# A change to a kernel

A Trainium2 kernel in Tile. Each change is traced through the code before it is run; then its result is given, and at the end why.

## The inputs

From the reference program:

~~~python
D_MODEL = 1024
BATCH = 1
SEQ = 512
DEPTH = 1
N_MEM = 256
GDN_HEADS = 8
GDN_DK = 128
GDN_DV = 128
GDN_KW = GDN_HEADS * GDN_DK
GDN_VW = GDN_HEADS * GDN_DV
SHORT_CONV = 4
CHUNK = 64
CONV_CH = D_MODEL
CONV_WIDTH = 31
XATTN_HEADS = 4
XATTN_HD = D_MODEL // XATTN_HEADS
D_FF = 2816
QKV_W = 2 * GDN_KW + GDN_VW
IN_SIZES = (QKV_W, GDN_VW, GDN_HEADS, GDN_HEADS, 2 * CONV_CH, 2 * D_MODEL)
IN_WIDTH = QKV_W + GDN_VW + 2 * GDN_HEADS + 2 * CONV_CH + 2 * D_MODEL
DN_ALPHA = (2 * DEPTH) ** 0.25
DN_BETA = (8 * DEPTH) ** -0.25
LN_EPS = 1e-5
RMS_EPS = 1e-6
kernel_name = "hybrid_gdn_conformer_deepnorm_block"
_first_inputs = setup_inputs
_narrow_inputs = setup_inputs
~~~

The reference program's inputs, by name, type and shape:

~~~text
x: float32 [1, 512, 1024]
mem: float32 [1, 256, 1024]
ffn1_wg: float32 [1, 1024, 2816]
ffn1_wu: float32 [1, 1024, 2816]
ffn1_wd: float32 [1, 2816, 1024]
ln1_g: float32 [1, 1024]
ln1_b: float32 [1, 1024]
w_in: float32 [1, 1024, 8208]
gdn_conv_qkv: float32 [1, 4, 3072]
gdn_a_log: float32 [1, 8]
gdn_dt_bias: float32 [1, 8]
gdn_norm_g: float32 [1, 128]
w_gdn_out: float32 [1, 1024, 1024]
conv_dw_w: float32 [1, 31, 1024]
conv_dw_b: float32 [1, 1024]
conv_ln_g: float32 [1, 1024]
conv_ln_b: float32 [1, 1024]
w_conv_out: float32 [1, 1024, 1024]
b_conv_out: float32 [1, 1024]
w_mix_out: float32 [1, 1024, 1024]
ln2_g: float32 [1, 1024]
ln2_b: float32 [1, 1024]
w_xq: float32 [1, 1024, 1024]
w_xkv: float32 [1, 1024, 2048]
w_xo: float32 [1, 1024, 1024]
ln3_g: float32 [1, 1024]
ln3_b: float32 [1, 1024]
ffn2_wg: float32 [1, 1024, 2816]
ffn2_wu: float32 [1, 1024, 2816]
ffn2_wd: float32 [1, 2816, 1024]
ln4_g: float32 [1, 1024]
ln4_b: float32 [1, 1024]
~~~

## The kernel

This version passes the check below. Parts that the changes do not touch are left out, as marked.

~~~python
from contextlib import ExitStack, contextmanager
import numpy as np
import concourse.bass as bass
import concourse.tile as tile
from concourse import mybir
F32 = mybir.dt.float32
F32R = mybir.dt.float32r
AF = mybir.ActivationFunctionType
ALU = mybir.AluOpType
AX = mybir.AxisListType
PSUM = bass.MemoryType.PSUM
DRAM = bass.MemoryType.DRAM
P = 128
SEQ = 512
D = 1024
KT = D // P
NT = SEQ // P
DFF = 2816
FT = DFF // P
TH = SEQ // 2
LEAD = 4
NMEM = 256
HEADS = 8
XH = 4
CW = 31
PAD = CW - 1
CPAGE = 544
NCHK = SEQ // P
LATE = 20000
TAPS = (5, 0.53, 4)
LAG = 3
PACE = dict(d=(6, 6), k=(6.6, 1.6, 4.6, 2.8), i=(37.5, 2, 3, 2, 2.3, 2, 2.5), b=(7.8, 1.25), s=(3.2, 2.1, 2.2, 1.8, 2.4, 2.1, 2.2, 1.5, 1.5, 3), q=(8, 5.5), v=(7.2,))
SLIP = 0
PAIRS = (2, 1)
GLU = 8 - sum(PAIRS)
WB = 4
BANKS = dict(prep=2, inv=1, scan=1)
LN_EPS = 1e-5
RMS_EPS = 1e-6
ALPHA = 2.0 ** 0.25
C_SC = 0
C_DW = C_SC + 96
C_DWB = C_DW + 8 * CW
C_BCO = C_DWB + 8
C_CLG = C_BCO + 8
C_CLB = C_CLG + 8
C_GNG = C_CLB + 8
C_ALOG = C_GNG + 1
C_DTB = C_ALOG + 8
NPAR = C_DTB + 8
K_ID, K_U, K_V, K_ONE = [i * P for i in range(4)]
NCON = 4 * P
def bc(ap, shape):
    return ap.broadcast_to(shape)
def paced(steps, waits):
    for _, w in zip(steps, waits, strict=True):
        yield w
class Agenda:
    def __init__(self):
        self.now, self.jobs = 0, []
    def start(self, chain):
        self._go([self.now, chain])
    def _go(self, job):
        w = next(job[1], None)
        if w is not None:
            job[0] += w
            self.jobs.append(job)
    def step(self):
        due = [j for j in self.jobs if j[0] <= self.now]
        for j in sorted(due, key=lambda j: j[0]):
            self.jobs.remove(j)
            j[0] = max(j[0], self.now - SLIP)
            self._go(j)
    def finish(self):
        while self.jobs:
            self.now = max(self.now, min(j[0] for j in self.jobs))
            self.step()
class Trail:
    def __init__(self, kn):
        self.kn, self.steps = kn, []
    def __getattr__(self, op):
        def go(*args, **kw):
            ins = getattr(self.kn.nc.vector, op)(*args, **kw)
            if self.kn.agenda:
                self.steps.append((self.kn.agenda.now, ins.ins))
            return ins
        return go
    def behind(self, ins, lag):
        agenda = self.kn.agenda
        if not agenda:
            return
        while len(self.steps) > 1 and self.steps[1][0] <= agenda.now - lag:
            self.steps.pop(0)
        if self.steps and self.steps[0][0] <= agenda.now - lag:
            self.kn.tc.add_manual_dep(ins.ins, self.steps[0][1].name, mybir.DependencyInfo(
                mybir.DependencyClass.NoSync, mybir.DependencyReason.DATA), reason="behind")
class Weights:
    def __init__(self, kn, seq, stops, depth):
        self.kn, self.seq, self.n, self.depth = kn, seq, len(seq), depth
        self.made, self.pos, self.tiles, self.places = 0, 0, {}, {}
        self.stops = stops + [self.n]
    def _make(self):
        kn, i = self.kn, self.made
        nc = kn.nc
        w = kn.wp.tile([P, 1024], F32, name=f"w{i}", tag="w", bufs=4)
        pool, th, tl, bufs, page = self.places.pop(i, (kn.wp, "wh", "wl", WB, 1024))
# ... lines 107 to 111 left out
        for j in range(0, 1024, step):
            if j % page == 0:
                ph = pool.tile([P, page], F32R, name=f"wh{i}_{j}", tag=th, bufs=bufs)
                pl = pool.tile([P, page], F32R, name=f"wl{i}_{j}", tag=tl, bufs=bufs)
# ... lines 116 to 118 left out
        self.tiles[i] = lambda s, e: tuple(t[:, s % step:(e - 1) % step + 1] for t in parts[s // step])
        self.made += 1
    def place(self, first, n, pool, th, tl, bufs, page=512):
        for i in range(self.pos + first, self.pos + first + n):
            assert i >= self.made
            self.places[i] = (pool, th, tl, bufs, page)
    def fill(self, n):
        while self.made < min(self.stops[0], self.pos + n):
            self._make()
    def next(self):
        self.fill(1 + self.depth)
        t = self.tiles.pop(self.pos)
        self.pos += 1
        return t
class Quads:
    TAGS = dict(a="wa", b="wb", c="wc", d="wd", s="w")
    def __init__(self, kn, pool, base, lead):
        self.kn, self.pool, self.base, self.lead = kn, pool, base, lead
        self.blocks = {}
    def block(self, j, name):
        if (j, name) not in self.blocks:
            kn, tag = self.kn, self.TAGS[name]
            pool, bufs = (kn.wp, 4) if tag == "w" else (self.pool, 2)
            t = pool.tile([P, 1024], F32, name=kn.nm("w" + name), tag=tag, bufs=bufs)
            if name != "s":
                kn.in_order(kn.nc.sync.dma_start(t, kn.a["wall"][self.base + 4 * j + "abcd".index(name)]))
            self.blocks[j, name] = t
        return self.blocks[j, name]
    def load(self, j, names):
        for n in names:
            self.block(j, n)
    def sums(self, j):
        g = self.kn.nc.vector
        a, c, d, s = (self.block(j, n) for n in "acds")
        g.tensor_tensor(s, c, d, op=ALU.add)
        g.tensor_tensor(c, a, c, op=ALU.subtract)
        g.tensor_tensor(a, s, a, op=ALU.subtract)
    def last_sum(self, j):
        a, b = self.block(j, "a"), self.block(j, "b")
        self.kn.nc.vector.tensor_tensor(b, b, a, op=ALU.subtract)
    def operand(self, j, p):
        kn = self.kn
        if p in "12" and j < self.lead:
            return kn.W.next()
        src = self.block(j, {"1": "a", "2": "b", "6": "a", "7": "c", "5": "s", "3": "b", "4": "d"}[p])
        h = kn.wp.tile([P, 1024], F32R, name=kn.nm("qh"), tag="wh", bufs=WB)
        l = kn.wp.tile([P, 1024], F32R, name=kn.nm("ql"), tag="wl", bufs=WB)
        kn.split(h, l, src)
        return lambda s, e: (h[:, s:e], l[:, s:e])
class LayerNorm:
    def __init__(self, kn, pool, small, i, res, scale, eps, dst, to_x, tags=("lngb", 2, "row"), blocks=None):
        self.kn, self.pool, self.small, self.eps, self.dst, self.to_x = kn, pool, small, eps, dst, to_x
        self.scale, self.blocks = scale, blocks
        nc = kn.nc
        gtag, gbufs, rtag = tags
        self.g, self.b = (pool.tile([P, D], F32, name=kn.nm("lngb"), tag=gtag, bufs=gbufs) for _ in range(2))
# ... lines 175 to 177 left out
        for t in range(NT):
            r = pool.tile([P, D], F32, name=kn.nm("row"), tag=rtag, bufs=NT)
            nc.sync.dma_start(r, res[t * P:(t + 1) * P, :])
            self.rows.append(r)
            self.stats.append(small.tile([P, 2, 6], F32, name=kn.nm("st"), tag="st", bufs=NT))
    def during(self, t):
        if self.to_x and t >= 2:
            self.to_stream(t - 2)
    def after(self, half, t, ps):
        nc = self.kn.nc
        hs = slice(half * 512, (half + 1) * 512)
        r, st = self.rows[t], self.stats[t]
        nc.vector.scalar_tensor_tensor(r[:, hs], r[:, hs], self.scale, ps, op0=ALU.mult, op1=ALU.add)
        nc.vector.bn_stats(st[:, half], r[:, hs])
        if half:
            self.normalise(t)
    def normalise(self, t):
        nc, r = self.kn.nc, self.rows[t]
        mv = self.small.tile([P, 4], F32, name=self.kn.nm("mv"), tag="mv", bufs=NT)
        nc.vector.bn_aggr(mv[:, 0:2], self.stats[t])
        nc.vector.tensor_scalar(mv[:, 2:3], mv[:, 1:2], self.eps, None, op0=ALU.add)
        nc.gpsimd.tensor_tensor(mv[:, 3:4], mv[:, 2:3], self.kn.mh[:, 0:1], op=ALU.pow)
        hs = [slice(0, 512), slice(512, D)]
        for s in hs:
            nc.vector.scalar_tensor_tensor(r[:, s], r[:, s], mv[:, 0:1], self.g[:, s], op0=ALU.subtract, op1=ALU.mult)
        for s in hs:
            nc.vector.scalar_tensor_tensor(r[:, s], r[:, s], mv[:, 3:4], self.b[:, s], op0=ALU.mult, op1=ALU.add)
            nc.sync.dma_start(self.dst[t * P:(t + 1) * P, s], r[:, s])
# ... lines 206 to 218 left out
    def rest(self):
        between = {2: lambda: self.to_stream(2), 3: lambda: self.to_stream(3)}
        return self.kn.eight([(b, (0, 1)) for b in ("11", "21", "12", "22")], between) if self.blocks else self.kn.a_four_first(between)
class Keep:
    def __init__(self, kn, hi, lo):
        self.kn, self.hi, self.lo = kn, hi, lo
    def during(self, t):
        pass
    def after(self, half, t, ps):
        s = slice(half * 512, (half + 1) * 512)
        self.kn.split(self.hi[:, t, s], self.lo[:, t, s], ps)
class Kern:
    def __init__(self, nc, tc, ctx, a, seq, stops, quads):
        self.nc, self.tc, self.a, self.quads = nc, tc, a, quads
        lead = ctx.enter_context(tc.tile_pool(name="lead", bufs=1))
        lead.tile([P, 480], F32, name="lead")
        self.wp = ctx.enter_context(tc.tile_pool(name="wp", bufs=1))
        self.cp = ctx.enter_context(tc.tile_pool(name="cp", bufs=1))
        self.accp = ctx.enter_context(tc.tile_pool(name="accp", bufs=1, space=PSUM))
        self.dr = ctx.enter_context(tc.tile_pool(name="dr", bufs=1, space=DRAM))
        self.W = Weights(self, seq, stops, 2)
        self.n, self.agenda, self.first_loads, self.zeros = 0, None, False, None
        self.V = Trail(self)
        cp = self.cp
        self.xh = cp.tile([P, 2, KT, TH], F32R, name="xh")
        self.xl = cp.tile([P, 2, KT, TH], F32R, name="xl")
        self.con = cp.tile([P, NCON], F32, name="con")
        self.par = cp.tile([P, 512], F32, name="par")
        self.ident = self.con[:, K_ID:K_ID + P]
        self.mh = self.par[:, NPAR:NPAR + 8]
    def load_consts(self):
        nc = self.nc
        self.in_order(nc.sync.dma_start(self.con, self.a["con"]))
        self.in_order(nc.sync.dma_start(self.par[:, 0:NPAR], self.a["par"]))
        self.zs = []
        for i in range(4):
            z = self.dr.tile([8 * (16 * SEQ + 16)], F32, name=f"zs{i}")
            self.in_order(nc.sync.dma_start(z, self.a["zero"]))
            self.zs.append(z)
        nc.vector.memset(self.mh, -0.5)
    def in_order(self, ins):
        if self.first_loads:
            self.tc.keep_in_program_order(ins)
    def nm(self, s):
        self.n += 1
        return f"{s}_{self.n}"
    def psum(self, tag):
        return self.ps.tile([P, 512], F32, name=self.nm(tag), tag=tag, bufs=self.banks[tag])
    def acc(self):
        return self.accp.tile([P, 512], F32, name=self.nm("acc"), tag="acc", bufs=4)
    def gp(self):
        return self.psum("gp")
    @contextmanager
    def psum_pool(self, name, **banks):
        with self.tc.tile_pool(name=name, bufs=1, space=PSUM, reuse_waits="tile") as self.ps:
            self.banks = banks
            yield
    @contextmanager
    def pages(self, name):
        with self.tc.tile_pool(name=name, bufs=1, reuse_waits="tile") as big, \
                self.tc.tile_pool(name=name + "s", bufs=1, reuse_waits="tile") as small:
            yield big, small
    def split(self, hi, lo, src):
        self.nc.scalar.copy(hi, src)
        self.V.tensor_tensor(lo, src, hi.bitcast(F32), op=ALU.subtract)
    def pcol(self, c, n=1):
        return self.par[:, c:c + n]
    def pin(self, ins, cols):
        if self.agenda:
            self.tc.keep_in_program_order(ins)
            self.agenda.now += max(cols, P) / 2400
    def mm(self, out, **kw):
        self.pin(self.nc.tensor.matmul(out, **kw), out.shape[-1] * (1 if kw["lhsT"].dtype == F32R else 4))
    def transpose4(self, out, src):
        for c in range(4):
            s = slice(c * P, (c + 1) * P)
            self.pin(self.nc.tensor.transpose(out[:, s], src[:, s], self.ident), 2 * P)
    def a_steps(self, ps, w, xh, xl, lo, hi, nk=KT):
        for k in range(nk):
            wh, wl = w(k * P, (k + 1) * P)
            self.mm(ps[:, lo:hi], lhsT=wh, rhs=xh(k, lo, hi), start=(k == 0), stop=False)
            self.mm(ps[:, lo:hi], lhsT=wl, rhs=xh(k, lo, hi), start=False, stop=False)
            self.mm(ps[:, lo:hi], lhsT=wh, rhs=xl(k, lo, hi), start=False, stop=(k == nk - 1))
            yield k
    def a_mm(self, ps, w, xh, xl, lo, hi, mid=None):
        for k in self.a_steps(ps, w, xh, xl, lo, hi):
            if mid and k == KT // 2:
                mid()
    def x_part(self, x, k, lo, hi):
        return x[:, :, k, :] if hi - lo == SEQ else x[:, lo // TH, k, lo % TH:(hi - 1) % TH + 1]
    def x_hi(self, k, lo, hi):
        return self.x_part(self.xh, k, lo, hi)
    def x_lo(self, k, lo, hi):
        return self.x_part(self.xl, k, lo, hi)
    def a_tile(self, xh=None, xl=None, n=SEQ):
        xh, xl = xh or self.x_hi, xl or self.x_lo
        ps = self.acc()
        self.a_mm(ps, self.W.next(), xh, xl, 0, n)
        return ps
    def a_four_first(self, between):
        xh, xl = self.x_hi, self.x_lo
        ws = [self.W.next() for _ in range(4)]
        ps = [self.acc() for _ in range(4)]
        for i, (p, w) in enumerate(zip(ps, ws)):
            self.a_mm(p, w, xh, xl, 0, 256, between.get(i))
        for p, w in zip(ps, ws):
            self.a_mm(p, w, xh, xl, 256, 512)
        return ps
    def b_mm(self, ps, w, k2, th, tl, first, last):
        wh, wl = w(k2 * 512, (k2 + 1) * 512)
        mm = self.nc.tensor.matmul
        mm(ps, lhsT=th, rhs=wh, start=first, stop=False)
        mm(ps, lhsT=th, rhs=wl, start=False, stop=False)
        mm(ps, lhsT=tl, rhs=wh, start=False, stop=last)
# ... lines 333 to 358 left out
    def raw(self, hf, k0):
        return lambda k: self.xh[:, hf, k0 + k], lambda k: self.xl[:, hf, k0 + k]
    def eight(self, order, between):
        banks, ws, i = {}, {}, 0
        for bank, ks in order:
            f, t = int(bank[0]) - 1, int(bank[1]) - 1
            if bank not in banks:
                banks[bank] = self.acc()
            for k in ks:
                if (f, k) not in ws:
                    ws[f, k] = self.W.next()
                self.product(banks[bank], ws[f, k], *self.raw(t, 4 * k), first=(k == 0), mid=between.get(i))
                i += 1
        return banks
# ... lines 373 to 386 left out
    def stream_blocks(self, pool):
        f = {}
        def load(n, hf, k0, steps=1, between=None):
            f[n] = pool.tile([P, 4, TH], F32, name=f"x{n}", tag="h", bufs=FT // 2)
            q = 4 // steps
            for i in range(0, 4, q):
                if i and between:
                    between()
                self.in_order(self.nc.sync.dma_start(f[n][:, i:i + q], self.a["xT"][k0 // 4, hf, :, i:i + q]))
            for i in range(0, 4, q):
                ks = slice(k0 + i, k0 + i + q)
                self.split(self.xh[:, hf, ks], self.xl[:, hf, ks], f[n][:, i:i + q])
# ... lines 399 to 405 left out
    def combinations(self, pool, f, page):
        V = self.nc.vector
        x = {"1": self.raw(0, 0), "2": self.raw(0, 4), "3": self.raw(1, 4)}
        def two_parts(t):
            h = pool.tile([P, 4, TH], F32R, name=self.nm("th"), tag="th", bufs=4)
            l = pool.tile([P, 4, TH], F32R, name=self.nm("tl"), tag="tl", bufs=4)
            self.split(h, l, t)
            return lambda k: h[:, k], lambda k: l[:, k]
# ... lines 414 to 428 left out
    def gate_up(self, i, pool, page, x, combine, banks):
# ... lines 430 to 441 left out
        ops, hs, X, Y, Z, sv = {}, [], {}, {}, {}, {}
        def tmp(tag):
            return pool.tile([P, SEQ], F32, name=self.nm(tag), tag=tag, bufs=2)
        def add_product(t, o):
            nc.scalar.activation(t[:, 0:TH], t[:, 0:TH], AF.Silu)
            nc.vector.tensor_tensor(o, t[:, 0:TH], t[:, TH:SEQ], op=ALU.mult)
# ... lines 448 to 468 left out
        def page_product(bank, o):
            t = pool.tile([P, TH], F32, name=self.nm("s"), tag="s", bufs=2)
            nc.scalar.activation(t, bank[:, 0:TH], AF.Silu)
            nc.vector.tensor_tensor(o, t, bank[:, TH:SEQ], op=ALU.mult)
# ... lines 473 to 517 left out
    def down(self, pool, hs, ln, tail, ahead):
# ... lines 519 to 522 left out
        def part(k):
            if k < FT and k not in parts:
                t = pool.tile([P, 2, SEQ], F32R, name=self.nm("hs"), tag=("wa", "wb", "wd")[k % 3], bufs=2)
                self.split(t[:, 0], t[:, 1], hs[k // 2][:, k % 2])
                parts[k] = t
        def mm(t, half, k, w):
            ts = slice(t * P, (t + 1) * P)
            self.b_mm(ps[t][half], w, half, parts[k][:, 0, ts], parts[k][:, 1, ts], k == 0, k == FT - 1)
# ... lines 531 to 549 left out
    def wake(self, pool):
        nc = self.nc
        z = pool.tile([P, SEQ], F32, name="z0", tag="sw", bufs=2)
        nc.vector.memset(z, 0.0)
        nc.scalar.activation(z[:, 0:8], z[:, 0:8], AF.Silu)
        ps = self.gp()
        def zeros(n):
            for _ in range(n):
                self.tc.keep_in_program_order(nc.tensor.matmul(
                    ps[:, 0:P], lhsT=z[:, P:2 * P], rhs=z[:, 2 * P:3 * P], start=True, stop=True))
        zeros(8)
        self.zeros = zeros
    def ffn(self, i, res, dst, blocks=None, kept=None):
        last = blocks is not None
        with self.psum_pool(f"psf{i}", gp=4), self.pages(f"ffn{i}") as (pool, small):
            n = FT // 2 - (4 if last else 0)
            made = []
            def page(shape, name):
                own = len(made) < n + 2 or not last
                made.append(name)
                return (pool if own else kept).tile(shape, F32, name=self.nm(name), tag="h", bufs=n if own else 4)
# ... lines 571 to 583 left out
    def gating(self, mp, ab):
        nc = self.nc
        absb = mp.tile([16, SEQ], F32, name="absb", tag="ug0", bufs=2)
# ... lines 587 to 592 left out
        def new(s):
            return self.small.tile(sh, F32, name=self.nm(s), tag=s, bufs=1)
        av, sp, e, d, s, s2, p = (new(x) for x in ("ga", "gsp", "ge", "gd", "gs", "gs2", "gpl"))
        self.beta, self.eg, self.edec, self.egl, self.g = (new(x) for x in ("beta", "eg", "edec", "egl", "g"))
        V = nc.vector
        V.tensor_tensor(av, tv[:, :, 0:8], bc(self.pcol(C_DTB, 8).unsqueeze(1), sh), op=ALU.add)
        nc.scalar.activation(e, av, AF.Abs)
        nc.scalar.activation(e, e, AF.Exp, scale=-1.0)
        V.tensor_scalar(d, e, 2.0, None, op0=ALU.add)
        V.reciprocal(d, d)
        V.tensor_tensor(s, e, d, op=ALU.mult)
        V.tensor_tensor(s2, s, s, op=ALU.mult)
# ... lines 605 to 607 left out
        V.scalar_tensor_tensor(p, p, 1.0, s, op0=ALU.add, op1=ALU.mult)
        V.tensor_scalar(sp, av, 0.0, None, op0=ALU.max)
        V.scalar_tensor_tensor(sp, p, 2.0, sp, op0=ALU.mult, op1=ALU.add)
        ea = self.small.tile([P, HEADS], F32, name="ea", tag="ea", bufs=1)
        nc.scalar.activation(ea, self.pcol(C_ALOG, 8), AF.Exp)
        V.scalar_tensor_tensor(self.g, sp, -1.0, bc(ea.unsqueeze(1), sh), op0=ALU.mult, op1=ALU.mult)
        nc.scalar.activation(e, tv[:, :, 8:16], AF.Exp, scale=-1.0)
        V.tensor_scalar(e, e, 1.0, None, op0=ALU.add)
        V.reciprocal(self.beta, e)
        self.gh, self.gl = (self.small.tile(sh, F32R, name=n, tag=n, bufs=1) for n in ("gh", "gl"))
        self.split(self.gh, self.gl, self.g)
        self.later = mp.tile([P, P], F32R, name="later", tag="later", bufs=1)
        nc.scalar.copy(self.later, self.con[:, K_V:K_V + P])
        self.idr = mp.tile([P, P], F32R, name="idr", tag="idr", bufs=1)
        nc.scalar.copy(self.idr, self.ident)
        self.never = mp.tile([P, P], F32R, name="never", tag="never", bufs=1)
        nc.scalar.activation(self.never, self.con[:, K_V:K_V + P], AF.Copy, scale=-32768.0)
        gf = self.g.rearrange("p c h -> p (c h)")
        cs = self.psum("prep")
        for j, k in enumerate((K_U, K_V, K_ONE)):
            nc.tensor.matmul(cs[:, j * 32:(j + 1) * 32], lhsT=self.con[:, k:k + P], rhs=gf, start=True, stop=True)
        for j, t in enumerate((self.eg, self.edec, self.egl)):
            nc.scalar.activation(t.rearrange("p c h -> p (c h)"), cs[:, j * 32:(j + 1) * 32], AF.Exp)
    def decays(self, mp, hs, dds):
        nc = self.nc
        banks = []
        for h, tag in zip(hs, ("inv", "scan")):
            ugs = []
            for i, g in enumerate((self.gh, self.gl)):
                ug = mp.tile([P, SEQ], F32R, name=self.nm("ug"), tag=f"ug{i}", bufs=2)
                for c in range(NCHK):
                    nc.scalar.activation(ug[:, c * P:(c + 1) * P], self.con[:, K_U:K_U + P], AF.Copy,
                                         scale=g[:, c, h:h + 1].bitcast(F32))
                ugs.append(ug)
            yield
            ps = self.psum(tag)
            for i, ug in enumerate(ugs):
                self.mm(ps, lhsT=self.later, rhs=ug, start=(i == 0), stop=False)
            self.mm(ps, lhsT=self.idr, rhs=bc(self.never.unsqueeze(1), [P, NCHK, P]), start=False, stop=True)
            banks.append(ps)
        for h, ps in zip(hs, banks):
            dds[h] = mp.tile([P, SEQ], F32, name=self.nm("dd"), tag="dd", bufs=9)
            nc.scalar.activation(dds[h], ps, AF.Exp)
    def conv4(self, ps, dst, mt):
        nc = self.nc
        w = lambda j: self.pcol(C_SC + 4 * mt + j)
        nc.scalar.activation(dst, ps, AF.Copy, scale=w(3))
        for j in (2, 1, 0):
            o = 3 - j
            self.V.scalar_tensor_tensor(dst[:, o:], ps[:, :SEQ - o], w(j), dst[:, o:], op0=ALU.mult, op1=ALU.add)
        nc.scalar.activation(dst, dst, AF.Silu)
    def pool_pin(self, ins):
        if self.agenda:
            self.tc.keep_in_program_order(ins)
    def pool_tt(self, out, x, y, op):
        self.pool_pin(self.nc.gpsimd.tensor_tensor(out, x, y, op=op))
    def rsqrt(self, x):
        self.pool_tt(x, x, self.mh[:, 0:4], ALU.pow)
    def sumsq(self, hp, out, x):
        for c in range(NCHK):
            jk = hp.tile([P, P], F32, name=self.nm("jk"), tag="jk", bufs=2)
            self.nc.scalar.activation(jk, x[:, c * P:(c + 1) * P], AF.Square, accum_out=out[:, c:c + 1])
    def scaled(self, hp, tag, bufs, src, s):
        t = hp.tile([P, SEQ], F32, name=self.nm(tag), tag=tag, bufs=bufs)
        for c in range(NCHK):
            self.nc.scalar.activation(t[:, c * P:(c + 1) * P], src[:, c * P:(c + 1) * P], AF.Copy, scale=s[:, c:c + 1])
        return t
    def head_k(self, hp, h, ps, dd, st):
        nc = self.nc
        sm = lambda s, bufs=4: self.small2.tile([P, NCHK], F32, name=self.nm(s), tag=s, bufs=bufs)
        kT = hp.tile([P, SEQ], F32, name=self.nm("kT"), tag="kT", bufs=2)
        self.conv4(ps, kT, 8 + h)
        yield
        tk = self.psum("prep")
        self.transpose4(tk, kT)
        rk, skb, skg, skd = sm("rk"), sm("skb"), sm("skg", 6), sm("skd", 6)
        self.sumsq(hp, rk, tk)
        yield
        self.V.tensor_scalar(rk, rk, RMS_EPS, None, op0=ALU.add)
        self.rsqrt(rk)
        self.V.tensor_tensor(skb, rk, self.beta[:, :, h], op=ALU.mult)
        self.V.tensor_tensor(skg, skb, self.eg[:, :, h], op=ALU.mult)
        self.V.tensor_tensor(skd, rk, self.edec[:, :, h], op=ALU.mult)
        kb = hp.tile([P, SEQ], F32, name=self.nm("kb"), tag="tmp", bufs=4)
        self.V.tensor_tensor(kb.rearrange("p (c d) -> p c d", d=P), tk.rearrange("p (c d) -> p c d", d=P),
                                bc(skb.unsqueeze(2), [P, NCHK, P]), op=ALU.mult)
        ktok = hp.tile([P, SEQ], F32, name=self.nm("ktok"), tag="ktok", bufs=3)
        nc.scalar.copy(ktok, tk)
        st.update(ktok=ktok, skg=skg, skd=skd)
        yield
        tkb = self.psum("prep")
        self.transpose4(tkb, kb)
        kbT = hp.tile([P, SEQ], F32, name=self.nm("kbT"), tag="tmp", bufs=4)
        nc.scalar.copy(kbT, tkb)
        d3 = dd.rearrange("p (c i) -> p c i", i=P)
        self.pool_tt(d3, d3, bc(rk.unsqueeze(2), [P, NCHK, P]), ALU.mult)
        st.update(kT=kT, dd=dd)
        yield
        mps = self.psum("prep")
        for c in range(NCHK):
            s = slice(c * P, (c + 1) * P)
            self.mm(mps[:, s], lhsT=kT[:, s], rhs=kbT[:, s], start=True, stop=True)
        MT = hp.tile([P, SEQ], F32, name=self.nm("MT"), tag="MT", bufs=3)
        self.V.tensor_tensor(MT, mps, dd, op=ALU.mult)
        st["MT"] = MT
        self.agenda.start(self.invert_blocks(hp, st))
        bm = self.bms[h % 2]
        b3, m3 = (t.rearrange("p (c i) -> p c i", i=P) for t in (bm, MT))
        for b in range(0, P, 32):
            nc.scalar.copy(b3[b:b + 16, :, b + 16:b + 32], m3[b:b + 16, :, b + 16:b + 32])
        st["bm"] = bm
    def invert_blocks(self, hp, st):
        nc = self.nc
        B, S, n = 16, SEQ, 32
        blk = hp.tile([n, B, B], F32, name=self.nm("blk"), tag="blk", bufs=2)
        X = hp.tile([n, B, B], F32, name=self.nm("xb"), tag="xb", bufs=2)
        tmp = hp.tile([n, 64], F32, name=self.nm("xt"), tag="xt", bufs=2)
        def diag(sc):
            return sc.rearrange("(b r) -> b r", b=8)[:, 0:B * S].rearrange("b (j s) -> b j s", s=S)
        sc = self.dr.tile([8 * (B * S + B)], F32, name=self.nm("scm"), tag="scm", bufs=2)
        nc.sync.dma_start(sc[0:P * S].rearrange("(p s) -> p s", s=S), st["MT"])
        for c in range(NCHK):
            nc.sync.dma_start(blk[c * 8:c * 8 + 8], diag(sc)[:, :, c * P:c * P + B])
        yield PACE["b"][0]
        self.pool_pin(nc.gpsimd.tensor_scalar(X, blk.rearrange("p j i -> p i j"), -1.0, None, op0=ALU.mult))
        self.pool_pin(nc.gpsimd.memset(X.rearrange("p i j -> p (i j)")[:, 0:B * B:B + 1], 1.0))
        for c in range(1, B - 1):
            if c % 2 == 0:
                yield PACE["b"][1]
            r = B - 1 - c
            tv = tmp[:, 0:r * c].rearrange("p (r m) -> p r m", m=c)
            self.pool_tt(tv, bc(blk[:, c, c + 1:B].unsqueeze(2), [n, r, c]), bc(X[:, c:c + 1, 0:c], [n, r, c]), ALU.mult)
            self.pool_tt(X[:, c + 1:B, 0:c], X[:, c + 1:B, 0:c], tv, ALU.subtract)
        XT = hp.tile([n, B, B], F32, name=self.nm("xbt"), tag="xbt", bufs=2)
        self.pool_pin(nc.gpsimd.tensor_copy(XT, X.rearrange("p i j -> p j i")))
        for src, tag in ((X, "X"), (XT, "Y")):
# ... lines 744 to 747 left out
            st[tag] = hp.tile([P, SEQ], F32, name=self.nm(tag), tag=tag, bufs=3)
            nc.sync.dma_start(st[tag], z[0:P * S].rearrange("(p s) -> p s", s=S))
    def invert_rest(self, hp, st):
        nc = self.nc
        mm = self.mm
        yield
        X, MT = st["X"], st["MT"]
        Y = st["Y"]
        v3 = lambda x: x.rearrange("p (c i) -> p c i", i=P)
        cs = [slice(c * P, (c + 1) * P) for c in range(NCHK)]
        bm = st["bm"]
        t1 = self.psum("inv")
        for s in cs:
            mm(t1[:, s], lhsT=bm[:, s], rhs=X[:, s], start=True, stop=True)
        t1s = hp.tile([P, SEQ], F32, name=self.nm("t1"), tag="t1", bufs=2)
        nc.scalar.copy(t1s, t1)
        yield
        z = self.psum("inv")
        for s in cs:
            mm(z[:, s], lhsT=Y[:, s], rhs=t1s[:, s], start=True, stop=True)
        self.V.tensor_tensor(X, X, z, op=ALU.subtract)
        self.V.transpose(Y, X)
        yield
        G = 32
        g = lambda x, c: x[:, c * G:(c + 1) * G]
        t1 = self.psum("inv")
        t1s = hp.tile([P, SEQ], F32, name=self.nm("t1"), tag="t1", bufs=2)
        lows = [(slice(b, b + G), slice(b + G, b + 2 * G)) for b in (0, 2 * G)]
        for up, lo in lows:
            for c in range(NCHK):
                mm(g(t1[lo], c), lhsT=MT[up, c * P + lo.start:c * P + lo.stop], rhs=X[up, c * P + up.start:c * P + up.stop],
                   start=True, stop=True)
        nc.scalar.copy(t1s[lows[0][1], 0:NCHK * G], t1[lows[0][1], 0:NCHK * G])
        nc.scalar.copy(t1s[lows[1][1], 0:NCHK * G], t1[lows[1][1], 0:NCHK * G])
        yield
        z = self.psum("inv")
        zv = z[:, 0:NCHK * G].rearrange("p (c i) -> p c i", i=G)
        up, lo = lows[0]
        for c in range(NCHK):
            mm(g(z[lo], c), lhsT=Y[lo, c * P + lo.start:c * P + lo.stop], rhs=g(t1s[lo], c), start=True, stop=True)
        for u, l in lows:
            for c in range(NCHK):
                mm(g(z[u], c), lhsT=g(t1s[l], c), rhs=Y[l, c * P + l.start:c * P + l.stop], start=True, stop=True)
        nc.scalar.activation(v3(X)[lo, :, up], zv[lo], AF.Copy, scale=-1.0)
        for u, l in lows:
            nc.scalar.activation(v3(Y)[u, :, l], zv[u], AF.Copy, scale=-1.0)
        H = 64
        yield
        t1 = self.psum("inv")
        for c in range(NCHK):
            mm(t1[H:P, c * H:(c + 1) * H], lhsT=MT[0:H, c * P + H:(c + 1) * P], rhs=X[0:H, c * P:c * P + H],
               start=True, stop=True)
        t1s = hp.tile([P, SEQ], F32, name=self.nm("t1"), tag="t1", bufs=2)
        nc.scalar.copy(t1s[H:P, 0:NCHK * H], t1[H:P, 0:NCHK * H])
        yield
        z = self.psum("inv")
        for c in range(NCHK):
            mm(z[0:H, c * H:(c + 1) * H], lhsT=t1s[H:P, c * H:(c + 1) * H], rhs=Y[H:P, c * P + H:(c + 1) * P],
               start=True, stop=True)
        nc.scalar.activation(v3(Y)[0:H, :, H:P], z[0:H, 0:NCHK * H].rearrange("p (c i) -> p c i", i=H), AF.Copy, scale=-1.0)
        yk = self.scaled(hp, "t1", 2, Y, st["skg"])
        yield
        nw = self.psum("inv")
        for s in cs:
            mm(nw[:, s], lhsT=st["ktok"][:, s], rhs=yk[:, s], start=True, stop=True)
        nwT = X
        nc.scalar.activation(nwT, nw, AF.Copy, scale=-1.0)
        self.V.tensor_tensor(v3(st["ktok"]), v3(st["ktok"]), bc(st["skd"].unsqueeze(2), [P, NCHK, P]), op=ALU.mult)
        st["Y"], st["nwT"] = Y, nwT
    def head_q(self, hp, h, ps, st):
        nc = self.nc
        qT = hp.tile([P, SEQ], F32, name=self.nm("qT"), tag="qT", bufs=3)
        self.conv4(ps, qT, h)
        yield
        tq = self.psum("prep")
        self.transpose4(tq, qT)
        sq = self.small2.tile([P, NCHK], F32, name=self.nm("ssq"), tag="ssq", bufs=4)
        self.sumsq(hp, sq, tq)
        self.V.tensor_scalar(sq, sq, RMS_EPS, P * RMS_EPS, op0=ALU.add, op1=ALU.mult)
        yield
        aps = self.psum("prep")
        for c in range(NCHK):
            s = slice(c * P, (c + 1) * P)
            self.mm(aps[:, s], lhsT=st["kT"][:, s], rhs=qT[:, s], start=True, stop=True)
        AT = hp.tile([P, SEQ], F32, name=self.nm("AT"), tag="AT", bufs=3)
        self.V.tensor_tensor(AT, aps, st["dd"], op=ALU.mult)
        st.update(qT=qT, AT=AT, ssq=sq)
    def head_v(self, hp, h, ps, st):
        vT = hp.tile([P, SEQ], F32, name=self.nm("vT"), tag="tmp", bufs=4)
        self.conv4(ps, vT, 16 + h)
        yield
        tv = self.psum("prep")
        self.transpose4(tv, vT)
        st["vb"] = self.scaled(hp, "vb", 3, tv, self.beta[:, :, h])
    def head_z(self, hp, h, ps, st):
        z = hp.tile([P, SEQ], F32, name=self.nm("z"), tag="z", bufs=3)
        self.nc.scalar.activation(z, ps, AF.Silu)
        st["z"] = z
    def scan(self, mp, hp, h, st, ozs):
        nc = self.nc
        mm = self.mm
        S = None
        o = st["vb"]
        sso = self.small2.tile([P, NCHK], F32, name=self.nm("sso"), tag="sso", bufs=2)
        for c in range(NCHK):
            s = slice(c * P, (c + 1) * P)
            yield
            ps = self.acc() if c % 2 else self.psum("scan")
            a_v, a_1, a_2, a_s = (ps[:, i * P:(i + 1) * P] for i in range(4))
            mm(a_v, lhsT=st["Y"][:, s], rhs=st["vb"][:, s], start=True, stop=(c == 0))
            if c:
                mm(a_v, lhsT=st["nwT"][:, s], rhs=S, start=False, stop=True)
                mm(a_1, lhsT=st["qT"][:, s], rhs=S, start=True, stop=True)
            vn = hp.tile([P, P], F32, name=self.nm("vn"), tag="vn", bufs=2)
            nc.scalar.copy(vn, a_v)
            if c:
                nc.scalar.activation(o[:, s], a_1, AF.Copy, scale=self.eg[:, c, h:h + 1])
            yield
            if c < NCHK - 1:
                mm(a_s, lhsT=st["ktok"][:, s], rhs=vn, start=True, stop=True)
            mm(a_2, lhsT=st["AT"][:, s], rhs=vn, start=True, stop=True)
            if c < NCHK - 1:
                Sn = hp.tile([P, P], F32, name=self.nm("S"), tag="S", bufs=4)
                if c:
                    self.V.scalar_tensor_tensor(Sn, S, self.egl[:, c, h:h + 1], a_s, op0=ALU.mult, op1=ALU.add)
                else:
                    self.V.tensor_copy(Sn, a_s)
                S = Sn
            if c:
                self.V.tensor_tensor(o[:, s], o[:, s], a_2, op=ALU.add)
            else:
                nc.scalar.copy(o[:, s], a_2)
            jk = hp.tile([P, P], F32, name=self.nm("jk"), tag="jk", bufs=2)
            nc.scalar.activation(jk, o[:, s], AF.Square, accum_out=sso[:, c:c + 1])
        yield
        self.V.scalar_tensor_tensor(sso, sso, 1.0 / P, st["ssq"], op0=ALU.mult, op1=ALU.add)
        self.rsqrt(sso)
        v3 = o.rearrange("p (c d) -> p c d", d=P)
        self.V.tensor_tensor(v3, v3, bc(sso.unsqueeze(2), [P, NCHK, P]), op=ALU.mult)
        yield
        t = self.psum("scan")
        self.transpose4(t, o)
        oz = mp.tile([P, SEQ], F32, name=self.nm("oz"), tag="dd", bufs=9)
        self.V.scalar_tensor_tensor(oz, t, self.pcol(C_GNG), st["z"], op0=ALU.mult, op1=ALU.mult)
        ozs.append(oz)
    def glu(self, mp, m, pl, pg):
        nc = self.nc
        c = mp.tile([P, CPAGE], F32, name=self.nm("c"), tag="c", bufs=8)
        self.pool_pin(nc.gpsimd.memset(c[:, 0:PAD], 0.0))
        nc.scalar.activation(c[:, PAD:PAD + SEQ], pg, AF.Sigmoid)
        self.V.tensor_tensor(c[:, PAD:PAD + SEQ], c[:, PAD:PAD + SEQ], pl, op=ALU.mult)
        return c
    def conv31(self, mp, m, c):
        V = self.nc.vector
        w = lambda j: self.pcol(C_DW + CW * m + j)
        a = mp.tile([P, SEQ], F32, name=self.nm("a31"), tag="a31", bufs=2)
        yield V.tensor_scalar(a, c[:, PAD:PAD + SEQ], w(CW - 1), self.pcol(C_DWB + m), op0=ALU.mult, op1=ALU.add)
        for j in range(CW - 2, 0, -1):
            yield V.scalar_tensor_tensor(a, c[:, j:j + SEQ], w(j), a, op0=ALU.mult, op1=ALU.add)
        yield V.scalar_tensor_tensor(c[:, 0:SEQ], c[:, 0:SEQ], w(0), a, op0=ALU.mult, op1=ALU.add)
    def taps(self, n):
        self.due += n
        while self.due >= 1 and self.convs:
            tap = next(self.convs[0], None)
            if tap is None:
                self.convs.pop(0)
                continue
            self.V.behind(tap, LAG)
            self.due -= 1
        self.due = min(self.due, 1)
    def conv_norm(self, mp, cs, t):
        nc = self.nc
        ts = slice(t * P, (t + 1) * P)
        zn = [mp.tile([P, 512], F32, name=self.nm("zn"), tag="a31", bufs=2) for _ in range(2)]
        st = self.small.tile([P, 2, 6], F32, name=self.nm("st"), tag="st", bufs=2)
        mv = self.small.tile([P, 4], F32, name=self.nm("mv"), tag="mv", bufs=2)
        tps = []
        for hf in range(2):
            tp = self.psum("prep")
            tps.append(tp)
            for i in range(4):
                nc.tensor.transpose(tp[:, i * P:(i + 1) * P], cs[4 * hf + i][:, ts], self.ident)
            nc.vector.bn_stats(st[:, hf], tp)
        nc.vector.bn_aggr(mv[:, 0:2], st)
        nc.vector.tensor_scalar(mv[:, 2:3], mv[:, 1:2], LN_EPS, None, op0=ALU.add)
        nc.gpsimd.tensor_tensor(mv[:, 3:4], mv[:, 2:3], self.mh[:, 0:1], op=ALU.pow)
        for hf in range(2):
# ... lines 935 to 937 left out
        for hf in range(2):
            tp = self.psum(("inv", "scan")[hf])
            for i in range(4):
                nc.tensor.transpose(tp[:, i * P:(i + 1) * P], zn[hf][:, i * P:(i + 1) * P], self.ident)
            for i in range(4):
                k = 4 * hf + i
                nc.scalar.activation(cs[k][:, ts], tp[:, i * P:(i + 1) * P], AF.Silu,
                                     bias=self.pcol(C_CLB + k), scale=self.pcol(C_CLG + k))
    def mixers(self, res, dst):
        nc, tc = self.nc, self.tc
        S = 512
        with self.pages("mix") as (mp, self.small), ExitStack() as ctx:
            ctx.enter_context(self.psum_pool("psm", **BANKS))
            self.small.tile([P, 8], F32, name="pad")
            cs, dds, self.convs, self.due = [], {}, [], 0
            def glu(pl, pg):
                m = len(cs)
                cs.append(self.glu(mp, m, pl, pg))
                self.convs.append(self.conv31(mp, m, cs[m]))
            ps = self.first
            for m in range(2):
# ... lines 959 to 967 left out
                        pass
            ozs = []
            with self.pages("heads") as (hp, self.small2):
                bufs = dict(kT=2, qT=3, ktok=3, MT=3, AT=3, vb=3, X=3, Y=3, tmp=4, z=3, bm=2, t1=2)
                def page(tag, dt=F32):
                    return hp.tile([P, S], dt, name=self.nm("pg"), tag=tag, bufs=bufs[tag])
                early = ["ktok", "X", "MT", "AT"] * 2
                late = ["bm", "t1", "ktok", "X", "MT", "AT", "bm", "t1"]
                hi_tags = ["kT"] * 2 + ["qT"] * 3 + ["z"] * 3
                lo_tags = ["vb"] * 3 + ["Y"] * 3 + ["tmp"] * 2
                def pages(srcs):
                    hi, lo = [], []
                    for s, th, tl in zip(srcs, hi_tags, lo_tags):
                        hi.append(page(th, F32R))
                        lo.append(page(tl, F32R))
                        self.split(hi[-1], lo[-1], s)
                    return hi, lo
                def gate(tag):
                    sg = page(tag)
                    nc.scalar.activation(sg, self.a_tile(), AF.Sigmoid)
                    return sg
                yp = []
                def tile_job(done):
                    ps = self.acc()
                    for k in self.a_steps(ps, self.W.next(), self.x_hi, self.x_lo, 0, SEQ):
                        if k == KT - 1:
                            done(ps)
                        yield
                def gate_done(tag):
                    def done(ps):
                        yp.append(page(tag))
                        nc.scalar.activation(yp[-1], ps, AF.Sigmoid)
                    return done
                sts = [{} for _ in range(HEADS)]
                def on_k(h):
                    def chain(ps):
                        yield from paced(self.head_k(hp, h, ps, dds[h], sts[h]), PACE["k"])
                        yield from paced(self.invert_rest(hp, sts[h]), PACE["i"])
                        yield from paced(self.scan(mp, hp, h, sts[h], ozs), PACE["s"])
                    return lambda ps: agenda.start(chain(ps))
                def on_q(h):
                    return lambda ps: agenda.start(paced(self.head_q(hp, h, ps, sts[h]), PACE["q"]))
                def on_v(h):
                    return lambda ps: agenda.start(paced(self.head_v(hp, h, ps, sts[h]), PACE["v"]))
                self.bms = [page("bm"), page("bm")]
                for t in self.bms:
                    nc.gpsimd.memset(t, 0.0)
                self.agenda = agenda = Agenda()
                for p in range(HEADS + 2):
# ... lines 1017 to 1025 left out
                    for i, done in enumerate(jobs):
                        if p == 0 and i in (0, 3):
                            hs = (4, 5) if i == 0 else (6, 7)
                            agenda.start(paced(self.decays(mp, hs, dds), PACE["d"]))
                        for _ in tile_job(done):
                            agenda.step()
# ... lines 1032 to 1048 left out
                for m in range(8):
# ... lines 1050 to 1052 left out
                    h = mp.tile([P, S], F32R, name=self.nm("yh"), tag="dd", bufs=9)
                    l = mp.tile([P, S], F32R, name=self.nm("yl"), tag="c", bufs=8)
# ... lines 1055 to 1062 left out
    def xattn(self, res, dst, blocks):
        nc, tc = self.nc, self.tc
        N = NMEM
        with self.psum_pool("psx", gp=4), self.pages("xat") as (xp, small):
            qh, ql = [], []
            def qsplit(ps):
                h = xp.tile([P, SEQ], F32R, name=self.nm("qh"), tag="qh", bufs=8)
                l = xp.tile([P, SEQ], F32R, name=self.nm("ql"), tag="ql", bufs=8)
                self.split(h, l, ps)
                qh.append(h)
                ql.append(l)
# ... lines 1074 to 1078 left out
            for i in range(4):
                ms = xp.tile([P, 512], F32, name=self.nm("ms"), tag="ms", bufs=1)
                nc.sync.dma_start(ms, self.a["memT"][i])
                h = xp.tile([P, 512], F32R, name=self.nm("mmh"), tag="mmh", bufs=4)
                l = xp.tile([P, 512], F32R, name=self.nm("mml"), tag="mml", bufs=4)
# ... lines 1084 to 1088 left out
            kh = xp.tile([P, KT, N], F32R, name="kh")
            kl = xp.tile([P, KT, N], F32R, name="kl")
# ... lines 1091 to 1093 left out
            vh = xp.tile([P, 2, D], F32R, name="vh")
            vl = xp.tile([P, 2, D], F32R, name="vl")
            mm = nc.tensor.matmul
            pes, oh, ol = {}, [], []
            def scores(hd):
                pes[hd] = []
                for t in range(NT):
# ... lines 1101 to 1107 left out
                    sm = small.tile([P, 4], F32, name=self.nm("sm"), tag="sm", bufs=8)
                    nc.vector.tensor_reduce(sm[:, 0:1], sp[:, 0:N], axis=AX.X, op=ALU.max)
                    nc.vector.tensor_scalar(sm[:, 1:2], sm[:, 0:1], -1.0 / 16.0, None, op0=ALU.mult)
                    pe = xp.tile([P, N], F32, name=self.nm("pe"), tag="pe", bufs=12)
# ... lines 1112 to 1115 left out
            def transposed(hd):
                out = []
                pT = [self.gp(), self.gp()]
                for t, pe in enumerate(pes[hd]):
                    for mt in range(2):
                        nc.tensor.transpose(pT[mt][:, t * P:(t + 1) * P], pe[:, mt * P:(mt + 1) * P], self.ident)
                for mt in range(2):
                    h = xp.tile([P, SEQ], F32R, name=self.nm("pth"), tag="mmh", bufs=4)
                    l = xp.tile([P, SEQ], F32R, name=self.nm("ptl"), tag="mml", bufs=4)
                    self.split(h, l, pT[mt])
                    out.append((h, l))
                return out
            def values(hd, pt):
                for f in range(2):
# ... lines 1130 to 1136 left out
                    h = xp.tile([P, SEQ], F32R, name=self.nm("aoh"), tag="qh", bufs=8)
                    l = xp.tile([P, SEQ], F32R, name=self.nm("aol"), tag="ql", bufs=8)
# ... lines 1139 to 1154 left out
    def run(self):
        nc = self.nc
        self.zi = 0
        rd = [self.dr.tile([SEQ, D], F32, name=f"res{i}") for i in range(3)]
        self.ffn(1, self.a["x"], rd[0])
        self.mixers(rd[0], rd[1])
        with self.tc.tile_pool(name="blk", bufs=1, reuse_waits="tile") as kept:
            blocks = {n: kept.tile([P, 4, TH], F32, name=f"x2{n}", tag="h", bufs=4) for n in "acbd"}
            self.xattn(rd[1], rd[2], blocks)
            self.ffn(2, rd[2], self.a["out"], blocks, kept)
def a_chunks(w):
    k, n = w.shape
    return [np.ascontiguousarray(w[:, m * P:(m + 1) * P].reshape(KT, P, P).transpose(1, 0, 2)).reshape(P, 1024)
            for m in range(n // P)]
def b_chunks(w):
    k, n = w.shape
    return [np.ascontiguousarray(w[2 * i * P:2 * (i + 1) * P, h * 512:(h + 1) * 512].reshape(2, P, 512).transpose(1, 0, 2)).reshape(P, 1024)
            for h in range(n // 512) for i in range(k // (2 * P))]
def d_chunks(w):
    return [np.ascontiguousarray(w[k * P:(k + 1) * P]) for k in range(FT)]
def quad_chunks(a, b):
    out = []
    for j in range(FT // 2):
        for f, h in ((0, 0), (0, 1), (1, 0), (1, 1)):
            c = slice((2 * j + f) * P, (2 * j + f + 1) * P)
            out.append(np.concatenate([m[h * 512:(h + 1) * 512, c].reshape(4, P, P).transpose(1, 0, 2).reshape(P, 512)
                                       for m in (a, b)], axis=1))
    return out
def tiles_of(v, n):
    return np.asarray(v).reshape(n, P).T
def constants():
    con = np.zeros((P, NCON), np.float32)
    i = np.arange(P)
    k, n = i[:, None], i[None, :]
    con[:, K_ID:K_ID + P] = k == n
    con[:, K_U:K_U + P] = k <= n
    con[:, K_V:K_V + P] = k > n
    con[:, K_ONE:K_ONE + P] = 1.0
    return con
# ... lines 1194 to 1255 left out
def kernel(**inputs):
    import concourse.bacc as bacc
    from concourse.bass_utils import run_bass_kernel_spmd
    arrays, seq, stops, quads = lay_out(inputs)
    nc = bacc.Bacc("TRN2", target_bir_lowering=False, num_devices=1, dynamic_dma_scratch_size=2048)
    a = {n: nc.dram_tensor(n, v.shape, mybir.dt.from_np(v.dtype), kind="ExternalInput").ap() for n, v in arrays.items()}
    a["out"] = nc.dram_tensor("out", (SEQ, D), F32, kind="ExternalOutput").ap()
    with tile.TileContext(nc) as tc, ExitStack() as ctx:
        Kern(nc, tc, ctx, a, seq, stops, quads).run()
    r = run_bass_kernel_spmd(nc, [arrays], core_ids=[0])
    return r.results[0]["out"].reshape(1, SEQ, D)
~~~

## The check

Each version is built for the chip and then run in the instruction-level simulator with its race detector on. The run must end, and the outputs must be finite and agree with the reference within bounds. A version can fail by a data race, a semaphore race, a deadlock, NaN or inf, wrong values, a read of memory that it has not written, or a refusal by the build. The simulator fills memory that was never written with NaN and refuses most reads of bytes that still belong to an earlier tile. Tile gives a tile its slot at its first write; tiles of one tag take their slots in the order in which the code first writes them, while other ready work may be reordered; a deadlock over slots is found when the kernel is built. The race detector takes semaphore waits and drains, with what follows from them, as order. Queue order serves between TensorE's matmuls and transposes, except in the row-tile case below; on another engine it does not order a compute instruction's write after an earlier compute instruction's read, whatever the distance. It also counts as data races, when nothing orders them, two engines on one PSUM bank and 32-partition quadrant, reads included; two matmuls from different row tiles of one tiling mode into one bank and quadrant; and two Pool instructions in which different Q7 cores both read or both write the same 16 partitions, the cores being counted from each operand's start partition. A wait on an engine's compute instruction covers its earlier compute instructions. Most reads of SBUF or PSUM bytes last written under another tensor's name are refused, padding included.

## Change 1, to the kernel above

~~~diff
--- before.py
+++ after.py
@@ -29,7 +29,7 @@
 LATE = 20000
 TAPS = (5, 0.53, 4)
 LAG = 3
-PACE = dict(d=(6, 6), k=(6.6, 1.6, 4.6, 2.8), i=(37.5, 2, 3, 2, 2.3, 2, 2.5), b=(7.8, 1.25), s=(3.2, 2.1, 2.2, 1.8, 2.4, 2.1, 2.2, 1.5, 1.5, 3), q=(8, 5.5), v=(7.2,))
+PACE = dict(d=(6, 6), k=(6.6, 1.6, 4.6, 2.8), i=(37.5, 2, 3, 2, 2.3, 2), b=(7.8, 1.25), s=(2.3, 1.8, 2, 1.6, 1.6, 2, 1.6, 1.6, 2, 1.6, 1.5, 1.5, 2.6), q=(8, 5.5), v=(7.2,))
 SLIP = 0
 PAIRS = (2, 1)
 GLU = 8 - sum(PAIRS)
@@ -675,7 +675,7 @@
     def head_k(self, hp, h, ps, dd, st):
         nc = self.nc
         sm = lambda s, bufs=4: self.small2.tile([P, NCHK], F32, name=self.nm(s), tag=s, bufs=bufs)
-        kT = hp.tile([P, SEQ], F32, name=self.nm("kT"), tag="kT", bufs=2)
+        kT = hp.tile([P, SEQ], F32, name=self.nm("kT"), tag="kT", bufs=3)
         self.conv4(ps, kT, 8 + h)
         yield
         tk = self.psum("prep")
@@ -686,14 +686,14 @@
         self.V.tensor_scalar(rk, rk, RMS_EPS, None, op0=ALU.add)
         self.rsqrt(rk)
         self.V.tensor_tensor(skb, rk, self.beta[:, :, h], op=ALU.mult)
-        self.V.tensor_tensor(skg, skb, self.eg[:, :, h], op=ALU.mult)
+        self.V.scalar_tensor_tensor(skg, skb, -1.0, self.eg[:, :, h], op0=ALU.mult, op1=ALU.mult)
         self.V.tensor_tensor(skd, rk, self.edec[:, :, h], op=ALU.mult)
         kb = hp.tile([P, SEQ], F32, name=self.nm("kb"), tag="tmp", bufs=4)
         self.V.tensor_tensor(kb.rearrange("p (c d) -> p c d", d=P), tk.rearrange("p (c d) -> p c d", d=P),
                                 bc(skb.unsqueeze(2), [P, NCHK, P]), op=ALU.mult)
         ktok = hp.tile([P, SEQ], F32, name=self.nm("ktok"), tag="ktok", bufs=3)
         nc.scalar.copy(ktok, tk)
-        st.update(ktok=ktok, skg=skg, skd=skd)
+        st.update(kT=kT, dd=dd, ktok=ktok, skg=skg, skd=skd)
         yield
         tkb = self.psum("prep")
         self.transpose4(tkb, kb)
@@ -701,7 +701,6 @@
         nc.scalar.copy(kbT, tkb)
         d3 = dd.rearrange("p (c i) -> p c i", i=P)
         self.pool_tt(d3, d3, bc(rk.unsqueeze(2), [P, NCHK, P]), ALU.mult)
-        st.update(kT=kT, dd=dd)
         yield
         mps = self.psum("prep")
         for c in range(NCHK):
@@ -805,15 +804,7 @@
             mm(z[0:H, c * H:(c + 1) * H], lhsT=t1s[H:P, c * H:(c + 1) * H], rhs=Y[H:P, c * P + H:(c + 1) * P],
                start=True, stop=True)
         nc.scalar.activation(v3(Y)[0:H, :, H:P], z[0:H, 0:NCHK * H].rearrange("p (c i) -> p c i", i=H), AF.Copy, scale=-1.0)
-        yk = self.scaled(hp, "t1", 2, Y, st["skg"])
-        yield
-        nw = self.psum("inv")
-        for s in cs:
-            mm(nw[:, s], lhsT=st["ktok"][:, s], rhs=yk[:, s], start=True, stop=True)
-        nwT = X
-        nc.scalar.activation(nwT, nw, AF.Copy, scale=-1.0)
         self.V.tensor_tensor(v3(st["ktok"]), v3(st["ktok"]), bc(st["skd"].unsqueeze(2), [P, NCHK, P]), op=ALU.mult)
-        st["Y"], st["nwT"] = Y, nwT
     def head_q(self, hp, h, ps, st):
         nc = self.nc
         qT = hp.tile([P, SEQ], F32, name=self.nm("qT"), tag="qT", bufs=3)
@@ -854,10 +845,14 @@
             yield
             ps = self.acc() if c % 2 else self.psum("scan")
             a_v, a_1, a_2, a_s = (ps[:, i * P:(i + 1) * P] for i in range(4))
-            mm(a_v, lhsT=st["Y"][:, s], rhs=st["vb"][:, s], start=True, stop=(c == 0))
+            v = st["vb"][:, s]
             if c:
-                mm(a_v, lhsT=st["nwT"][:, s], rhs=S, start=False, stop=True)
+                mm(a_2, lhsT=st["kT"][:, s], rhs=S, start=True, stop=True)
                 mm(a_1, lhsT=st["qT"][:, s], rhs=S, start=True, stop=True)
+                v = hp.tile([P, P], F32, name=self.nm("u"), tag="u", bufs=2)
+                self.V.scalar_tensor_tensor(v, a_2, st["skg"][:, c:c + 1], st["vb"][:, s], op0=ALU.mult, op1=ALU.add)
+                yield
+            mm(a_v, lhsT=st["Y"][:, s], rhs=v, start=True, stop=True)
             vn = hp.tile([P, P], F32, name=self.nm("vn"), tag="vn", bufs=2)
             nc.scalar.copy(vn, a_v)
             if c:
@@ -885,7 +880,7 @@
         v3 = o.rearrange("p (c d) -> p c d", d=P)
         self.V.tensor_tensor(v3, v3, bc(sso.unsqueeze(2), [P, NCHK, P]), op=ALU.mult)
         yield
-        t = self.psum("scan")
+        t = self.acc()
         self.transpose4(t, o)
         oz = mp.tile([P, SEQ], F32, name=self.nm("oz"), tag="dd", bufs=9)
         self.V.scalar_tensor_tensor(oz, t, self.pcol(C_GNG), st["z"], op0=ALU.mult, op1=ALU.mult)
@@ -968,7 +963,7 @@
                         pass
             ozs = []
             with self.pages("heads") as (hp, self.small2):
-                bufs = dict(kT=2, qT=3, ktok=3, MT=3, AT=3, vb=3, X=3, Y=3, tmp=4, z=3, bm=2, t1=2)
+                bufs = dict(kT=3, qT=3, ktok=3, MT=3, AT=3, vb=3, X=3, Y=3, tmp=4, z=3, bm=2, t1=2)
                 def page(tag, dt=F32):
                     return hp.tile([P, S], dt, name=self.nm("pg"), tag=tag, bufs=bufs[tag])
                 early = ["ktok", "X", "MT", "AT"] * 2
~~~

### Trace

1. The hunks, in order.
   - PACE: `i` goes from 7 waits to 6, `s` from 10 to 13.
   - `head_k`: tag `kT` goes from 2 to 3 slots of 2048 B.
   - `head_k`: `skg` becomes -skb·eg, and `kT`, `dd` enter `st` one segment earlier (the later `st.update` goes).
   - `invert_rest`: `yk`, `nw`, `nwT`, one yield and the `st["Y"]` store go; the ktok·skd multiply stays.
   - `scan`: for c>0, k·S goes into `a_2`, a new tile `u` (tag `u`, 2 × 512 B) is made, a yield is added, then one `a_v` matmul follows.
   - `scan` end: the transpose bank comes from `acc` instead of tag `scan`.
   - `mixers`: `bufs` has kT=3.

2. `zip(steps, waits, strict=True)` demands exact counts. Yields left in `invert_rest`: at the start, after the first t1s, after `V.transpose`, after the two t1s copies, after `H = 64`, after the 64-wide t1s. That is 6, and `i` has 6. In `scan`, c=0 gives 2, c=1..3 give 3 each (9), and the tail gives 2: 13 in all. `s` lists 13 numbers. The lengths agree.

3. Is the algebra kept? Before: nwT = -(ktokᵀ·diag(skg)·Y), so `a_v` = Yᵀvb - Yᵀ·diag(skg)·ktok·S, with ktok the raw transpose of kT. Now `a_2` = kT[:,s]ᵀ·S = k·S, u = a_2·(-skb·eg) + vb, and `a_v` = Yᵀu. These are the same. For c=0, v is vb, as before. The only printed reader of `skg` besides the new line was the removed `scaled` call, so the sign flips once. `kT` stays unnormalised after `conv4`, which matches raw ktok.

4. Names. `Y = st["Y"]` is the tile that `invert_blocks` stores and the later lines update in place, so losing `st["Y"] = Y` changes nothing. No printed line reads `nwT` any more. The ktok multiply now has no earlier matmul reading raw ktok; it precedes the scan in the same chain, so `a_s` reads the scaled tile.

5. Can `head_q` now see `dd` before the Pool multiply by rk? The dict entry comes after two waits (8.2) instead of three (12.8). `head_q` reads `dd` after its own 8+5.5 = 13.5. Formerly the entry shared a segment with the multiply, and its presence proved the order; q's pace is unchanged. A q job started after its k job reads at more than 13.5 from the k start, past 12.8. The job order is in lines left out, but nothing printed pulls q ahead.

6. PSUM in a scan trip, c=1, one `acc` bank. PE writes `a_2` (columns 128–255 or its own 128-column quarter) and `a_1`, each start=True, stop=True. VectorE reads `a_2` into u. PE writes `a_v` with start=True. The Trainium skill's PSUM page says that flag clears the bits of the bank, not the data, so `a_1` survives; no group is open across it, since every group is one matmul. ScalarE then reads `a_v` and `a_1`, PE writes `a_s` and rewrites `a_2`. That rewrite needs vn, which needs `a_v`, which needs u: the VectorE read is finished. Same-bank pairs on two engines are made dependent by Tile. No collision is left unordered.

7. The vb alias: `o = st["vb"]`, and ScalarE overwrites o[:,s] with scaled `a_1`. The u instruction reads vb[:,s] earlier in the program, so the write is tracked as a write after read. Chunk c+1 of vb is untouched by chunk c.

8. Operand legality. The u instruction has one PSUM input, one SBUF input and a [P,1] fp32 scalar, all from partition 0. The `skg` instruction takes SBUF inputs of [P,4], one with a stride. kT and S are both F32 for the matmul. `u` is written whole before `a_v` reads it.

9. Does kT's longer life deadlock its slots? Its last read is now at scan c=3. From k's start: k 15.6 + i 48.8 + nine waits of s, 16.5, make 80.9. Head h+3 needs the slot at three passes, so a pass must exceed about 27. One tile job is 24 × 512/2400 = 5.12; four per head are 20.5. Chain matmuls per head: k 1.7, inversion 3.6, q 1.3, v 0.4, scan 4.1, about 11.1. A pass is then about 31.6, or 95 for three. The first passes have fewer finished chains but also the decays and possibly extra jobs; their job list is left out. In the old version ktok, with 3 slots, lived from 8.2 to 80.7, a similar span. The slot frees before the next first write.

10. Other slots. `scan` has one bank, used for c=0 and c=2; its last use is 14.5 after scan start, below a pass, so two heads do not interleave. An `acc` bank for odd c is held about 3–5, under one tile job, against 4 banks; the transpose bank is read at once. `u` needs the `a_v` of two chunks before, already emitted. `skg` has 6 slots for a span under three passes. `t1` loses a use and X frees earlier. ktok's last read moves from 80.7 to 78.9, qT's from 82.9 to 80.9, the scan's end from 88.9 to 88.1; late gate pages are not squeezed more.

11. The `kT` pages: `page` uses bufs 3 and `head_k` uses 3, so the tag agrees. Two F32R pages fit in three slots.

12. Space, in bytes, from printed tags: heads pages 35 × 2048 = 71680; blk, xb, xbt 6144; xt 512; jk, vn, u 3072; S 2048; sum 83456. small2 is 832. mp: dd 18432, c 17408, ug 8192, a31 4096, three constants 1536; 49664. small about 2048, cp 36864, wp 49152, lead 1920. Total 223936, against 229376 - 2048 of scratch, about 227,200. It fits by about 3,200, though left-out lines of `mixers` could add a tag.

13. Weighing: the pace counts, algebra, bank order and slots close. The riskiest new access is the scan's read of `st["kT"]` late in a head's life; `tag="kT", bufs=3` with the waits above closes it. Residual doubt sits in the unseen job list and space. The forecast is a pass.

Verdict before the run: it passes the check (chance of passing: 86 in 100).

### Result

The version passed the check. It also gave the right result on a Trainium2 chip.

## Why change 1 passed

A near version deadlocked:

~~~text
DeadlockException: Deadlock detected!
Tile pg_990_8125 (needed by I-8127, InstTensorCopy from kernel.py::282) is waiting for a slot of tag 'kT' of pool 'heads' (bufs=4); all of that tag's slots are held by kT_691_6277, kT_761_6696, kT_837_7134, pg_988_8121.
Tile scan_864_7303 (needed by I-7304, InstMatmult from kernel.py::295) is waiting for a slot of tag 'scan' of pool 'psm' (bufs=1); all of that tag's slots are held by scan_860_7283.
Tile wh82_0_7466 (needed by I-7468, InstTensorCopy from kernel.py::282) is waiting for a slot of tag 'wh' of pool 'wp' (bufs=4); all of that tag's slots are held by wh78_0_7048, wh79_0_7164, wh80_0_7276, wh81_0_7357.
[cut]
~~~

From that version to this one:

~~~diff
--- before.py
+++ after.py
@@ -30,5 +30,5 @@
 TAPS = (5, 0.53, 4)
 LAG = 3
-PACE = dict(d=(6, 6), k=(6.6, 1.6, 4.6, 2.8), i=(37.5, 2, 3, 2, 2.3, 2), b=(7.8, 1.25), s=(2.5, 2.1, 2.2, 1.8, 1.8, 2.4, 1.8, 2.1, 2.2, 1.8, 1.5, 1.5, 3), q=(8, 5.5), v=(7.2,))
+PACE = dict(d=(6, 6), k=(6.6, 1.6, 4.6, 2.8), i=(37.5, 2, 3, 2, 2.3, 2), b=(7.8, 1.25), s=(2.3, 1.8, 2, 1.6, 1.6, 2, 1.6, 1.6, 2, 1.6, 1.5, 1.5, 2.6), q=(8, 5.5), v=(7.2,))
 SLIP = 0
 PAIRS = (2, 1)
@@ -676,5 +676,5 @@
         nc = self.nc
         sm = lambda s, bufs=4: self.small2.tile([P, NCHK], F32, name=self.nm(s), tag=s, bufs=bufs)
-        kT = hp.tile([P, SEQ], F32, name=self.nm("kT"), tag="kT", bufs=4)
+        kT = hp.tile([P, SEQ], F32, name=self.nm("kT"), tag="kT", bufs=3)
         self.conv4(ps, kT, 8 + h)
         yield
@@ -881,5 +881,5 @@
         self.V.tensor_tensor(v3, v3, bc(sso.unsqueeze(2), [P, NCHK, P]), op=ALU.mult)
         yield
-        t = self.psum("scan")
+        t = self.acc()
         self.transpose4(t, o)
         oz = mp.tile([P, SEQ], F32, name=self.nm("oz"), tag="dd", bufs=9)
@@ -964,5 +964,5 @@
             ozs = []
             with self.pages("heads") as (hp, self.small2):
-                bufs = dict(kT=4, qT=3, ktok=3, MT=3, AT=3, vb=3, X=3, Y=3, tmp=4, z=3, bm=2, t1=2)
+                bufs = dict(kT=3, qT=3, ktok=3, MT=3, AT=3, vb=3, X=3, Y=3, tmp=4, z=3, bm=2, t1=2)
                 def page(tag, dt=F32):
                     return hp.tile([P, S], dt, name=self.nm("pg"), tag=tag, bufs=bufs[tag])
~~~

What decides is the one-slot `scan` tag and the kept TensorE order. `BANKS = dict(prep=2, inv=1, scan=1)` gives one bank; a chunk takes it with `self.psum("scan")`, then yields before its last matmuls into it. `pin` holds matmuls and transposes in program order. If another head's traced transpose claims that bank inside the yield, it waits for a release that needs matmuls pinned behind it. This rule follows from the code.

The near version ended `scan` with `t = self.psum("scan")`. Its message names scan_864, needed by I-7304, and says that the slot it waits for is held by scan_860. The reported line matches the transpose in `transpose4` when lines are counted from the copy in `split`; so scan_864 is that final bank. The likely holder is a chunk of the next head; the message names it only as scan_860, with no head or chunk. The waiting kT page and `wh` tile have higher ids and are likely the pile-up behind it.

The passing version says `t = self.acc()`, one of four banks, so the head scans take that tag only for chunks 0 and 2 (`decays` and `conv_norm` also take it). The `s` list also brings the tail transpose forward from 26.7 to 23.7 after scan start. Each edit alone: not run. Before the change the tail also used `scan`, at 22.0; only the timetable kept it off another head's chunk.

The trace in hindsight. The forecast was right. Step 10 decided it: in `scan` the one-bank tag serves c=0 and c=2, with last use at 14.5, and the tail goes to `acc`. Step 13 instead ranked the kT read as riskiest. Step 10 is incomplete in its users of the tag `scan`: `decays` and `conv_norm` take it as well.

Step 6 is false in "columns 128–255": `a_2` is quarter 2, columns 256–383.

Step 9's 31.6 per pass guesses at a left-out job list. With it, the near tail at 26.7 would precede the next chunk 0 at 34.1, yet the near version deadlocked; so the estimate and the listed waits together do not give the real order of those heads. The other sums recount correctly, among them 80.9, 88.1 and 223936 bytes.

The pass settles the doubts about space, the kT slots and the unseen jobs.

To carry over. When interleaved chains share a one-slot PSUM tag and TensorE order is pinned, check whether any chain can claim the bank while another holds it across a yield, above all when the waits between segments are changed.
